# A change to a kernel

A Trainium2 kernel in Tile for eight cores. Each change is traced through the code before it is run; then its result is given, and at the end why.

## The inputs

From the reference program:

~~~python
D_MODEL = 2048
BATCH = 1
SEQ = 256
DEPTH = 1
HEAD_DIM = 128
N_HEADS_TOTAL = D_MODEL // HEAD_DIM
N_HEADS_MOBA = N_HEADS_TOTAL // 2
N_HEADS_SB = N_HEADS_TOTAL - N_HEADS_MOBA
W_MOBA = N_HEADS_MOBA * HEAD_DIM
W_SB = N_HEADS_SB * HEAD_DIM
D_MIX = W_MOBA + W_SB
D_FF = -(-8 * D_MODEL // (3 * 256)) * 256
MOBA_BLOCK = 256
MOBA_TOPK = 3
MOBA_Q_CHUNK = 32
SB_Q_BLOCK = 128
ROPE_THETA = 500000.0
ROT_DIM = HEAD_DIM // 4
RMS_EPS = 1e-6
FFN_RES_SCALE = 0.5
kernel_name = "hybrid_moba_stickbreaking_macaron_block"
_drawn_inputs = setup_float32
def setup_float32(seed: int = 0) -> dict:
    key = jax.random.key(0)
    ks = jax.random.split(key, 20)
    def w(k, shape, fan_in):
        return jax.random.normal(k, shape, jnp.float32) * (fan_in ** -0.5)
    def gain(k, n):
        return 1.0 + 0.02 * jax.random.normal(k, (DEPTH, n), jnp.float32)
    return {
        "x": jax.random.normal(ks[0], (BATCH, SEQ, D_MODEL), jnp.float32),
        "ffn1_pre_g": gain(ks[1], D_MODEL),
        "ffn1_w_gate": w(ks[2], (DEPTH, D_MODEL, D_FF), D_MODEL),
        "ffn1_w_up": w(ks[3], (DEPTH, D_MODEL, D_FF), D_MODEL),
        "ffn1_w_down": w(ks[4], (DEPTH, D_FF, D_MODEL), D_FF),
        "ffn1_post_g": gain(ks[5], D_MODEL),
        "mix_pre_g": gain(ks[6], D_MODEL),
        "w_in": w(ks[7], (DEPTH, D_MODEL, 3 * D_MIX), D_MODEL),
        "moba_out_g": gain(ks[8], W_MOBA),
        "sb_out_g": gain(ks[9], W_SB),
        "w_out": w(ks[10], (DEPTH, D_MIX, D_MODEL), D_MIX),
        "mix_post_g": gain(ks[11], D_MODEL),
        "ffn2_pre_g": gain(ks[12], D_MODEL),
        "ffn2_w_gate": w(ks[13], (DEPTH, D_MODEL, D_FF), D_MODEL),
        "ffn2_w_up": w(ks[14], (DEPTH, D_MODEL, D_FF), D_MODEL),
        "ffn2_w_down": w(ks[15], (DEPTH, D_FF, D_MODEL), D_FF),
        "ffn2_post_g": gain(ks[16], D_MODEL),
    }
def setup_float32(seed=0):
    import zlib
    import numpy as np
    out = dict(_drawn_inputs(seed))
    spreads = {}
    factors = {'ffn1_pre_g': 3.313,
     'ffn1_post_g': 4.795,
     'mix_pre_g': 2.767,
     'moba_out_g': 24.58,
     'sb_out_g': 23.548,
     'mix_post_g': 11.931,
     'ffn2_pre_g': 20.59,
     'ffn2_post_g': 36.637}
    for name, (base, spread) in spreads.items():
        noise = np.random.default_rng([zlib.crc32(name.encode()), seed]).standard_normal(out[name].shape)
        drawn = base * np.exp(spread * noise) if base else spread * noise
        out[name] = __import__('jax').numpy.asarray(drawn.astype(out[name].dtype))
    for name, factor in factors.items():
        out[name] = (out[name] * factor).astype(out[name].dtype)
    return out
def setup_inputs():
    return {k: jnp.asarray(v).astype(jnp.bfloat16) for k, v in setup_float32(0).items()}
~~~

## The kernel

This version passes the check below.

~~~python
from contextlib import ExitStack
import numpy as np
from concourse import mybir
from concourse.masks import make_identity
import concourse.bass as bass
BF = mybir.dt.bfloat16
F32 = mybir.dt.float32
AF = mybir.ActivationFunctionType
ALU = mybir.AluOpType
AX = mybir.AxisListType
EPS = 1e-6
NEG = -1.0e30
def input_shard_spec():
    c = ("core_a", "core_b", "hbm")
    return {
        "ffn1_w_gate": (None, None, c),
        "ffn1_w_up": (None, None, c),
        "ffn1_w_down": (None, c, None),
        "ffn2_w_gate": (None, None, c),
        "ffn2_w_up": (None, None, c),
        "ffn2_w_down": (None, None, c),
        "w_out": (None, None, c),
        "ffn1_post_g": (None, c),
        "mix_post_g": (None, c),
        "ffn2_post_g": (None, c),
    }
def _tables():
    import ml_dtypes
    bf = ml_dtypes.bfloat16
    i = np.arange(128)
    tb = np.zeros((2, 128, 3, 128), np.float32)
    for ty in range(2):
        if ty == 0:
            mz = np.where(i[:, None] <= i[None, :], 0.0, NEG)
        else:
            mz = np.where(i[:, None] < i[None, :], 0.0, NEG)
            tb[ty, :, 2] = np.where(i[:, None] >= i[None, :], -1.0, 0.0)
        tb[ty, :, 0] = mz
        tb[ty, :, 1] = mz.T
    inv = 500000.0 ** (-np.arange(0, 32, 2, dtype=np.float32) / 32)
    ang = np.arange(256, dtype=np.float32)[:, None] * inv[None, :].astype(np.float32)
    cos, sin = np.cos(ang), np.sin(ang)
    rt = np.zeros((2, 128, 130), np.float32)
    for ty in range(2):
        cs, sn = (cos, sin) if ty == 0 else (np.ones_like(cos), np.zeros_like(sin))
        for h in range(2):
            sl = slice(h * 128, (h + 1) * 128)
            rt[ty, :, h * 64:(h + 1) * 64] = np.concatenate([cs[sl], cs[sl], -sn[sl], sn[sl]], axis=1)
        rt[ty, :, 128 + ty] = 1.0
    return tb.reshape(2, 128, 384).astype(bf), rt
GROUPS = [(256, 448), (0, 256)]
TILES = {2: (0, 0), 3: (0, 128), 4: (0, 256), 5: (0, 384), 0: (1, 0), 1: (1, 128)}
ORD = [(t, r) for t in (2, 3, 4) for r in range(8)] + [(5, r) for r in range(4)] + [(t, r) for t in (0, 1) for r in range(8)]
def kernel(tc, ins, outs):
    nc = tc.nc
    out = outs[0]
    x = ins["x"]
    RG = [list(range(8))]
    tbn, rtn = _tables()
    tb_d = nc.inline_tensor(tbn, name="tb_c")
    rt_d = nc.inline_tensor(rtn, name="rt_c")
    pid = nc.sync.partition_id()
    why = "the partition id is in range(8)"
    ty = nc.s_assert_within(pid >> 2, 0, 1, skip_runtime_bounds_check_because=why)
    hp = nc.s_assert_within(pid & 3, 0, 3, skip_runtime_bounds_check_because=why)
    base = nc.s_assert_within(pid * 256 + ty * 2048, 0, 3840, skip_runtime_bounds_check_because=why)
    sync_dep = mybir.DependencyInfo(mybir.DependencyClass.Sync, mybir.DependencyReason.DATA)
    E = mybir.EngineType
    with ExitStack() as st:
        sb = st.enter_context(tc.sbuf_pool(name="sb", bufs=1))
        wk = st.enter_context(tc.sbuf_pool(name="wk", bufs=2))
        w1 = st.enter_context(tc.sbuf_pool(name="w1", bufs=1))
        pm = st.enter_context(tc.psum_pool(name="pm", bufs=4))
        ps = st.enter_context(tc.psum_pool(name="ps", bufs=4))
        def smt(shape, dt=F32):
            return ps.tile(shape, dt, name="sm", tag="sm")
        def mmt(shape):
            return pm.tile(shape, F32, name="mm", tag="mm")
        a_all = [sb.tile([128, 8, 256], BF, name=f"a_all{t}") for t in range(5)]
        a_rem = sb.tile([64, 8, 256], BF, name="a_rem")
        xgd = [sb.tile([128, 8, 256], BF, name=f"xgd{h}") for h in range(2)]
        o_all = [a_all[0], a_all[1]]
        y_all = [a_all[2], a_all[3]]
        SN = ("y", "x1", "o", "w", "x2", "z")
        S = {(n, h): sb.tile([128, 128], F32, name=f"S{n}{h}") for n in SN for h in range(2)}
        ident = sb.tile([128, 128], BF, name="ident")
        make_identity(nc, ident[:])
        for t_ in S.values():
            nc.gpsimd.memset(t_[:], 0.0)
        cc = st.enter_context(tc.collective(
            replica_groups=RG, shared_outs=[t_[:] for t_ in a_all + [a_rem] + xgd + list(S.values())], sems=32))
        sems = iter(cc.sems)
        st.enter_context(tc.manual_schedule(engines={E.PE, E.Activation, E.DVE, E.Pool, E.SP}))
        m8 = sb.tile([128, 16, 256], BF, name="m8")
        xt = m8[:].rearrange("p (a r) f -> p a r f", a=2)
        xv = x[0].rearrange("(a p) (r f) -> p a r f", p=128, r=8)
        flight = []
        def load(o, i, kb, limit=1100):
            d = nc.sync.dma_start(out=o, in_=i)
            tot = 0
            for p, k in reversed(flight):
                tot += k
                if tot >= limit:
                    tc.add_manual_dep(d.ins, p.ins.name, sync_dep, reason="few loads in flight")
                    break
            flight.append((d, kb))
            return d
        G = sb.tile([128, 128], BF, name="G")
        nc.vector.memset(G[:], 0.0)
        G2 = sb.tile([128, 128], BF, name="G2")
        nc.vector.memset(G2[:], 0.0)
        sel = sb.tile([128, 2, 128], F32, name="sel")
        nc.vector.memset(sel[:], 0.0)
        nc.vector.memset(sel[0:8, 1], 1.0 / 1024)
        nc.vector.memset(sel[0:4, 1], 0.0)
        nc.vector.memset(sel[0:4, 0], 1.0 / 1024)
        nc.scalar.dma_start(out=G[0:16, :], in_=ins["ffn1_pre_g"][0].rearrange("(c p) -> c p", p=128))
        for o, n, nm in ((32, 2, "ffn1_post_g"), (64, 2, "mix_post_g")):
            nc.gpsimd.dma_start(out=G[o:o + n, :], in_=ins[nm][0].rearrange("(c p) -> c p", p=128))
        g2row = sb.tile([128, 256], BF, name="g2row")
        nc.gpsimd.dma_start(out=g2row[:], in_=ins["ffn2_post_g"][0:1, :].broadcast_to([128, 256]))
        nc.scalar.preload_act_table_set("natural_log_exp_and_others")
        identF_ = sb.tile([128, 128], F32, name="identF")
        identF = identF_[:]
        nc.vector.tensor_copy(identF, ident[:])
        onesF = sb.tile([128, 128], F32, name="onesF")
        nc.vector.memset(onesF[:], 1.0)
        onesB = sb.tile([128, 128], BF, name="onesB")
        nc.vector.memset(onesB[:], 1.0)
        c1 = sb.tile([128, 128], F32, name="c1")
        nc.vector.memset(c1[:], 4.0 / 2048)
        c2 = sb.tile([128, 128], F32, name="c2")
        nc.vector.memset(c2[:], 1.0 / 2048)
        epsc = sb.tile([128, 2], F32, name="epsc")
        nc.vector.memset(epsc[:, 0:1], EPS)
        nc.vector.memset(epsc[:, 1:2], 4 * EPS)
        def rsqrt(o, i, n, k=0, scale=1.0):
            l = w1.tile([128, 256], F32, name="lnt")
            nc.scalar.activation(l[:, 0:n], i, AF.Ln, scale=scale, bias=epsc[:, k:k + 1])
            nc.scalar.activation(o, l[:, 0:n], AF.Exp, scale=-0.5)
        def ag(d, a, pat="R p f -> S p R f", how="repeat"):
            s = next(sems)
            inc = cc.remote_dma_broadcast_einops(d, a, remote_sem=s, **{how: pat})
            cc.wait_inc(s, inc, acquire=[d])
        def ag_row(key, row):
            ag(S[key][0:8, :], row[:], "R p f -> S (R p) f")
        def mm(o, l, r, start, stop):
            nc.tensor.matmul(o, l, r, start=start, stop=stop, skip_group_check=True)
        rem_copies = {1: [], 2: []}
        xo_tok = sb.tile([128, 2, 256], BF, name="xo_tok")
        tb = sb.tile([128, 3, 128], BF, name="tb")
        rt = sb.tile([128, 130], F32, name="rt")
        def load_small():
            load(xo_tok[:], x[0].rearrange("(a p) f -> p a f", p=128)[:, :, bass.ds(pid * 256, 256)], 128, 9999)
            for o, nm in ((34, "mix_pre_g"), (66, "ffn2_pre_g")):
                load(G[o:o + 2, :], ins[nm][0, bass.ds(pid * 256, 256)].rearrange("(c p) -> c p", p=128), 1, 9999)
            for j, nm in enumerate(("moba_out_g", "sb_out_g")):
                load(G[36 + 2 * j:38 + 2 * j, :], ins[nm][0, bass.ds(hp * 256, 256)].rearrange("(c p) -> c p", p=128), 1, 9999)
            load(tb[:], tb_d[bass.ds(ty, 1), :, :].rearrange("o p (a b) -> p (o a) b", a=3), 96, 9999)
            load(rt[:], rt_d[bass.ds(ty, 1), :, :].rearrange("o p a -> p (o a)"), 65, 9999)
        def load_gu(f):
            W = {}
            for g, (c0, wid) in enumerate(GROUPS):
                for kp in range(4):
                    w = sb.tile([128, 4, 2, wid], BF, tag=f"w{g}{kp}", name=f"w{f}{g}{kp}")
                    if f == 1 and g == 0:
                        load(xt[:, :, 2 * kp:2 * kp + 2], xv[:, :, 2 * kp:2 * kp + 2], 256, 9999)
                    for j, nm in enumerate(("gate", "up")):
                        src = ins[f"ffn{f}_w_{nm}"][0].rearrange("(k p) f -> p k f", p=128)
                        if f == 1:
                            load(w[:, :, j, :], src[:, 4 * kp:4 * kp + 4, c0:c0 + wid], wid, 9999)
                        else:
                            n = 2 if g == 0 else 4
                            for k in range(0, 4, n):
                                load(w[:, k:k + n, j, :], src[:, 4 * kp + k:4 * kp + k + n, c0:c0 + wid], wid * n // 4, 430)
                    W[g, kp] = w
                    if f == 1 and g == 0 and kp == 2:
                        load_small()
                    if g == 0:
                        wr = sb.tile([128, 4, 2, 64], BF, tag=f"wr{kp}", name=f"wr{f}{kp}")
                        rem_copies[f].append((wr, w))
                        W[5, kp] = wr
            return W
        def copy_rem(f, kp):
            wr, w = rem_copies[f][kp]
            nc.vector.tensor_copy(wr[:, :, 0, :], w[:, :, 0, 384:448])
            nc.gpsimd.tensor_copy(wr[:, :, 1, :], w[:, :, 1, 384:448])
        def load_down1():
            src = ins["ffn1_w_down"][0]
            D = {}
            for t in (2, 3, 4, 5, 0, 1):
                n = 64 if t == 5 else 128
                w = sb.tile([128, 2048], BF, tag=f"wd{t}", name=f"wd1{t}")
                if t == 5:
                    nc.gpsimd.memset(w[64:128, :], 0.0)
                load(w[0:n], src[t * 128 if t < 5 else 640:(t * 128 if t < 5 else 640) + n, :], 4 * n)
                D[t] = w
            return D
        def load_down2():
            src = ins["ffn2_w_down"][0].rearrange("(r q) f -> r q f", r=8)
            D = {}
            for t in (2, 3, 4, 5, 0, 1):
                if t == 5:
                    w = sb.tile([128, 4, 256], BF, tag="wd5", name="wd25")
                    rem = src[:, 640:704, :].rearrange("(i two) p f -> two p i f", two=2)
                    for two in range(2):
                        load(w[64 * two:64 * two + 64], rem[two], 128)
                else:
                    w = sb.tile([128, 8, 256], BF, tag=f"wd{t}", name=f"wd2{t}")
                    load(w[:], src[:, t * 128:t * 128 + 128, :].rearrange("r p f -> p r f"), 512)
                D[t] = w
            return D
        W1 = load_gu(1)
        g1 = sb.tile([128, 16], F32, name="g1")
        xg = [sb.tile([128, 4, 256], BF, name=f"xg{i}") for i in range(4)]
        ss0 = sb.tile([128, 2, 4], F32, name="ss0")
        def x_piece(i):
            tp = smt([128, 4, 256], BF)
            for c in range(4):
                for h in range(2):
                    nc.tensor.transpose(tp[:, c, h * 128:(h + 1) * 128],
                                        xt[:, h, 2 * i + c // 2, (c % 2) * 128:(c % 2) * 128 + 128], ident[:])
            if i == 0:
                gps = smt([128, 128], BF)
                nc.tensor.transpose(gps[:, 0:16], G[0:16, :], ident[0:16, 0:16])
                nc.vector.tensor_copy(g1[:], gps[:, 0:16])
            nc.vector.tensor_tensor(out=xg[i][:, 0:3], in0=tp[:, 0:3],
                                    in1=g1[:, 4 * i:4 * i + 3].unsqueeze(2).broadcast_to([128, 3, 256]), op=ALU.mult)
            nc.scalar.activation(xg[i][:, 3, :], tp[:, 3, :], AF.Copy, scale=g1[:, 4 * i + 3:4 * i + 4])
            copy_rem(1, i)
            for h in range(2):
                jk = w1.tile([128, 2, 256], BF, name="jk0")
                nc.scalar.activation(jk[:], xt[:, h, 2 * i:2 * i + 2], AF.Square, accum_out=ss0[:, h, i:i + 1])
        def gu_mm(W, bank, t, c, j, rhs, sl, start, stop):
            g, off = TILES[t]
            if t == 5:
                mm(bank[:, 0, sl], W[5, c // 4][:, c % 4, :, :].rearrange("p a b -> p (a b)"), rhs, start, stop)
            else:
                mm(bank[:, j, sl], W[g, c // 4][:, c % 4, j, off:off + 128], rhs, start, stop)
        def gu_evac(bank, t, R, send=True):
            n = 64 if t == 5 else 128
            gs = wk.tile([128, 256], F32, name="gs", tag="yg")
            us = wk.tile([128, 256], F32, name="us", tag="yn")
            e = wk.tile([128, 256], F32, name="e", tag="xn")
            a = sb.tile([128, 256], BF, name="a_send", tag=f"a_send{t}")
            nc.vector.tensor_tensor(out=gs[:n], in0=bank[:n, 0, :], in1=R[:n], op=ALU.mult)
            nc.scalar.activation(e[:n], gs[:n], AF.Silu)
            if t == 5:
                nc.vector.tensor_tensor(out=us[:n], in0=bank[64:128, 0, :], in1=R[64:128], op=ALU.mult)
            else:
                nc.vector.tensor_tensor(out=us[:n], in0=bank[:, 1, :], in1=R[:], op=ALU.mult)
            nc.vector.tensor_tensor(out=a[:n], in0=us[:n], in1=e[:n], op=ALU.mult)
            if not send:
                if t == 5:
                    nc.gpsimd.memset(a[64:128], 0.0)
            elif t == 5:
                ag(a_rem[:], a[:64])
            else:
                ag(a_all[t][:], a[:])
            return a
        def pack_rem(f):
            ar = sb.tile([128, 4, 256], BF, tag="ar", name=f"ar{f}")
            v = a_rem[:].rearrange("p (i two) f -> two p i f", two=2)
            for two in range(2):
                nc.vector.tensor_copy(ar[64 * two:64 * two + 64], v[two])
            return ar
        R0 = sb.tile([128, 256], F32, name="R0")
        banks = {t: mmt([128, 2, 256]) for t in (2, 3, 4, 5)}
        full = slice(0, 256)
        def g0(c):
            rhs = xg[c // 4][:, c % 4, :]
            for j in range(2):
                for t in (2, 3, 4):
                    gu_mm(W1, banks[t], t, c, j, rhs, full, c == 0 and j == 0, c == 15)
            gu_mm(W1, banks[5], 5, c, 0, rhs, full, c == 0, c == 15)
        x_piece(0)
        for i in range(4):
            g0(4 * i)
            g0(4 * i + 1)
            if i < 3:
                x_piece(i + 1)
            else:
                break
            g0(4 * i + 2)
            g0(4 * i + 3)
        gps = smt([128, 128], BF)
        nc.tensor.transpose(gps[:], G[:], ident[:])
        gT = sb.tile([128, 128], F32, name="gT")
        nc.vector.tensor_copy(gT[:], gps[:])
        gp1, gm, gpm, g2 = gT[:, 32:34], gT[:, 34:36], gT[:, 64:66], gT[:, 66:68]
        xo = [sb.tile([128, 2, 128], F32, name=f"xo{h}") for h in range(2)]
        tp = smt([128, 2, 2, 128], BF)
        for h in range(2):
            for j in range(2):
                nc.tensor.transpose(tp[:, h, j, :], xo_tok[:, h, j * 128:(j + 1) * 128], ident[:])
            nc.vector.tensor_copy(xo[h][:], tp[:, h])
        colM, colS = rt[:, 128:129], rt[:, 129:130]
        gout = sb.tile([128, 2], F32, name="gout")
        nc.vector.tensor_scalar(gout[:], gT[:, 36:38], colM, None, op0=ALU.mult)
        nc.vector.scalar_tensor_tensor(out=gout[:], in0=gT[:, 38:40], scalar=colS, in1=gout[:], op0=ALU.mult, op1=ALU.add)
        flags = sb.tile([128, 2, 128], BF, name="flags")
        nc.vector.tensor_scalar(flags[:, 0], onesB[:], colM, None, op0=ALU.mult)
        nc.vector.tensor_scalar(flags[:, 1], onesB[:], colS, -1.0, op0=ALU.mult, op1=ALU.mult)
        rope = rt[:, 0:128].rearrange("p (h f) -> p h f", h=2)
        MBz = tb[:, 0:1, :].broadcast_to([128, 2, 128])
        MBq, nTri, nOne, fOne = tb[:, 1, :], tb[:, 2, :], flags[:, 1], flags[:, 0]
        g0(14)
        g0(15)
        ssum = sb.tile([128, 2], F32, name="ssum")
        rs0 = sb.tile([128, 2], F32, name="rs0")
        nc.vector.tensor_reduce(out=ssum[:], in_=ss0[:], axis=AX.X, op=ALU.add)
        rsqrt(rs0[:], ssum[:], 2, 0, 1.0 / 2048)
        nc.scalar.preload_act_table_set("silu_and_others")
        dg = sb.tile([128, 2, 128], F32, name="dg")
        for h in range(2):
            nc.vector.tensor_scalar(dg[:, h, :], identF, rs0[:, h:h + 1], None, op0=ALU.mult)
        rp = smt([128, 256])
        mm(rp[:], onesF[:], dg[:].rearrange("p a b -> p (a b)"), True, True)
        nc.vector.tensor_copy(R0[:], rp[:])
        D1 = load_down1()
        wv = ins["w_in"][0].rearrange("(k p) f -> p k f", p=128)
        win = []
        for kp in range(4):
            w = sb.tile([128, 4, 3, 256], BF, name=f"win{kp}")
            for s_ in range(3):
                load(w[:, :, s_, :], wv[:, 4 * kp:4 * kp + 4, bass.ds(base + s_ * 1024, 256)], 256)
            win.append(w)
        for j in range(4):
            load(m8[:, 4 * j:4 * j + 4], ins["w_out"][0].rearrange("(k p) f -> p k f", p=128)[:, 4 * j:4 * j + 4], 256, 430)
        wo = m8
        acts = {}
        for t in (2, 3, 4, 5):
            acts[t] = gu_evac(banks[t], t, R0, False)
        def g1_tile(t):
            b = smt([128, 2, 256])
            for j in range(2):
                for c in range(16):
                    gu_mm(W1, b, t, c, j, xg[c // 4][:, c % 4, :], full, c == 0, c == 15)
            acts[t] = gu_evac(b, t, R0, False)
        g1_tile(0)
        g1_tile(1)
        def col(g, n=128):
            return g.unsqueeze(2).broadcast_to([128, 2, n])
        def row_step(key, sq):
            p = smt([128, 128])
            for ft in range(2):
                mm(p[:], onesB[:], sq[:, ft, :], ft == 0, ft == 1)
            row = sb.tile([1, 128], F32, tag=f"row{key[1]}", name="row")
            nc.scalar.activation(row[:], p[0:1, :], AF.Copy)
            ag_row(key, row)
        def sum_chain(h, *args):
            y = smt([128, 2, 128])
            for r in range(8):
                mm(y[:].rearrange("p a b -> p (a b)"), ident[:], y_all[h][:, r, :], r == 0, r == 7)
            yield from norm_chain(h, y[:], *args)
        def norm_chain(h, y, n1, n2, gain, gnext, cst, k):
            sq = wk.tile([128, 2, 128], BF, name="sqs", tag="sqs")
            yg = wk.tile([128, 2, 128], F32, name="yg", tag="yg")
            yn = wk.tile([128, 2, 128], F32, name="yn", tag="yn")
            xn = wk.tile([128, 2, 128], F32, name="xn", tag="xn")
            nc.scalar.activation(sq[:], y, AF.Square)
            nc.vector.tensor_tensor(out=yg[:], in0=y, in1=col(gain), op=ALU.mult)
            nc.vector.tensor_tensor(out=yn[:], in0=yg[:], in1=col(gnext), op=ALU.mult)
            nc.vector.tensor_tensor(out=xn[:], in0=xo[h][:], in1=col(gnext), op=ALU.mult)
            yield
            row_step((n1, h), sq)
            yield
            p = smt([128, 128])
            mm(p[:], cst[:], S[n1, h][:], True, True)
            R = wk.tile([128, 128], F32, name="Rn")
            rsqrt(R[:], p[:], 128, k)
            Rb = R[:].unsqueeze(1).broadcast_to([128, 2, 128])
            xs = sb.tile([128, 2, 128], BF, tag=f"xs{h}", name=f"xs{n1}{h}")
            nc.vector.tensor_tensor(out=yn[:], in0=yn[:], in1=Rb, op=ALU.mult)
            nc.vector.tensor_tensor(out=xs[:], in0=yn[:], in1=xn[:], op=ALU.add)
            ag(xgd[h][:], xs[:].rearrange("p a b -> p (a b)"))
            nc.vector.tensor_tensor(out=yg[:], in0=yg[:], in1=Rb, op=ALU.mult)
            nc.vector.tensor_tensor(out=xo[h][:], in0=xo[h][:], in1=yg[:], op=ALU.add)
            sq2 = wk.tile([128, 2, 128], BF, name="sqs", tag="sqs")
            nc.scalar.activation(sq2[:], xo[h][:], AF.Square)
            yield
            row_step((n2, h), sq2)
        def run(gen, at):
            n = 0
            for n, _ in enumerate(gen):
                for c in at.get(n, ()):
                    next(c, None)
        def down1(h):
            yp = sb.tile([128, 2048], BF, tag=f"w1{h}", name=f"yp{h}")
            for b in range(4):
                y = mmt([128, 4, 128])
                for n, t in enumerate((2, 3, 4, 5, 0, 1)):
                    for c in range(4):
                        mm(y[:, c, :], D1[t][:, (4 * b + c) * 128:(4 * b + c + 1) * 128],
                           acts[t][:, h * 128:(h + 1) * 128], n == 0 and c == 0, n == 5)
                    yield
                o, i = yp[:, b * 512:(b + 1) * 512], y[:].rearrange("p a b -> p (a b)")
                if b % 2 == 0:
                    nc.vector.tensor_copy(o, i)
                else:
                    nc.scalar.activation(o, i, AF.Copy)
            ag(y_all[h][:], yp[:], "R p (S f) -> S p R f", "rearrange")
        run(down1(0), {})
        nc.scalar.preload_act_table_set("natural_log_exp_and_others")
        cA = sum_chain(0, "y", "x1", gp1, gm, c1, 1)
        run(down1(1), {11: [cA], 15: [cA]})
        next(cA)
        cB = sum_chain(1, "y", "x1", gp1, gm, c1, 1)
        W2 = load_gu(2)
        qkT = [sb.tile([128, 4, 128], BF, name=f"qkT{h}") for h in range(2)]
        vs = [sb.tile([128, 256], BF, name=f"vs{h}") for h in range(2)]
        rs1 = [sb.tile([128, 2], F32, name=f"rs1{h}") for h in range(2)]
        def qkv(h, qk, v):
            for part in range(2):
                for c in range(16):
                    lhs = xgd[h][:].rearrange("p r (a b) -> p (r a) b", a=2)[:, c, :]
                    w = win[c // 4]
                    if part == 0:
                        mm(qk[:].rearrange("p a b -> p (a b)"), lhs, w[:, c % 4, 0:2, :].rearrange("p a b -> p (a b)"), c == 0, c == 15)
                    else:
                        mm(v[:], lhs, w[:, c % 4, 2, :], c == 0, c == 15)
                    yield
        def attn_chain(h, qk, v):
            r = rs1[h]
            sp_ = smt([128, 1])
            mm(sp_[:], S["x1", h][:], c2[:, 0:1], True, True)
            rsqrt(r[:, 0:1], sp_[:], 1)
            nc.vector.tensor_scalar(r[:, 1:2], r[:, 0:1], 128.0 ** -0.25, None, op0=ALU.mult)
            yield
            b = w1.tile([128, 4, 128], BF, name="qkb")
            t1 = w1.tile([128, 4, 32], F32, name="t1")
            t2 = w1.tile([128, 4, 32], F32, name="t2")
            nc.scalar.activation(b[:], qk[:], AF.Copy, scale=r[:, 1:2])
            nc.vector.tensor_tensor(out=t1[:], in0=b[:, :, 0:32], in1=rope[:, h:h + 1, 0:32].broadcast_to([128, 4, 32]), op=ALU.mult)
            nc.vector.tensor_tensor(out=t2[:, :, 0:16], in0=b[:, :, 16:32], in1=rope[:, h:h + 1, 32:48].broadcast_to([128, 4, 16]), op=ALU.mult)
            nc.vector.tensor_tensor(out=t2[:, :, 16:32], in0=b[:, :, 0:16], in1=rope[:, h:h + 1, 48:64].broadcast_to([128, 4, 16]), op=ALU.mult)
            nc.vector.tensor_tensor(out=b[:, :, 0:32], in0=t1[:], in1=t2[:], op=ALU.add)
            yield
            tp = smt([128, 4, 128], BF)
            for j in range(4):
                nc.tensor.transpose(tp[:, j, :], b[:, j, :], ident[:])
            nc.vector.tensor_copy(qkT[h][:], tp[:])
            yield
            nk = h + 1
            Q = qkT[h]
            Z = smt([128, nk, 256])
            for kt in range(nk):
                for hd in range(2):
                    mm(Z[:, kt, hd * 128:(hd + 1) * 128], qkT[kt][:, 2 + hd, :], Q[:, hd, :], kt == 0 and hd == 0, False)
            mm(Z[:, h, :].rearrange("p (a b) -> p a b", a=2), ident[:], MBz, False, True)
            Sc = smt([128, 2, nk * 128])
            for hd in range(2):
                for kt in range(nk):
                    mm(Sc[:, hd, kt * 128:(kt + 1) * 128], Q[:, hd, :], qkT[kt][:, 2 + hd, :], hd == 0 and kt == 0, False)
                mm(Sc[:, hd, h * 128:(h + 1) * 128], ident[:], MBq, False, True)
            e = wk.tile([128, nk, 256], F32, name="zab", tag="zab")
            nc.scalar.activation(e[:], Z[:], AF.Abs)
            nc.scalar.activation(e[:], e[:], AF.Exp, scale=-1.0)
            nc.scalar.activation(e[:], e[:], AF.Ln, bias=1.0)
            m = wk.tile([128, 2], F32, name="mx")
            nc.vector.tensor_reduce(out=m[:], in_=Sc[:], axis=AX.X, op=ALU.max)
            dm = wk.tile([128, 2, 128], BF, name="dm")
            for hd in range(2):
                nc.vector.tensor_scalar(dm[:, hd, :], ident[:], m[:, hd:hd + 1], -1.0, op0=ALU.mult, op1=ALU.mult)
            sp = w1.tile([128, nk, 256], F32, name="spl", tag="spl")
            s1 = w1.tile([128, nk, 256], BF, name="sph", tag="sph")
            s2 = w1.tile([128, nk, 256], BF, name="spw", tag="spw")
            nc.vector.scalar_tensor_tensor(out=sp[:], in0=Z[:], scalar=0.0, in1=e[:], op0=ALU.max, op1=ALU.add)
            nc.vector.tensor_copy(s1[:], sp[:])
            nc.vector.tensor_tensor(out=s2[:], in0=sp[:], in1=s1[:], op=ALU.subtract)
            yield
            nc.scalar.activation(vs[h][:], v[:], AF.Copy, scale=r[:, 0:1])
            for kt in range(nk):
                mm(Z[:, kt, :], fOne, dm[:].rearrange("p a b -> p (a b)"), False, False)
                for n, s_ in enumerate((s1, s2)):
                    mm(Z[:, kt, :], nTri, s_[:, kt, :], False, kt == h and n == 1)
                    if kt < h:
                        mm(Z[:, kt, :], nOne, s_[:, h, :], False, n == 1)
            aT = w1.tile([128, nk, 256], BF, name="aT", tag="aT")
            nc.scalar.activation(aT[:], Z[:], AF.Exp)
            yield
            D = smt([128, 256])
            for kt in range(nk):
                mm(D[:], fOne, aT[:, kt, :], kt == 0, kt == h)
            O = smt([128, 2, 128])
            for hd in range(2):
                for kt in range(nk):
                    mm(O[:, hd, :], vs[kt][:, hd * 128:(hd + 1) * 128], aT[:, kt, hd * 128:(hd + 1) * 128], kt == 0, kt == h)
            rd = wk.tile([128, 256], F32, name="rd", tag="rd")
            nc.scalar.activation(rd[:], D[:], AF.Ln, bias=colS)
            nc.scalar.activation(rd[:], rd[:], AF.Exp, scale=-1.0)
            og = sb.tile([128, 2, 128], BF, name=f"og{h}")
            for hd in range(2):
                nc.vector.scalar_tensor_tensor(out=og[:, hd], in0=O[:, hd], scalar=gout[:, hd:hd + 1],
                                               in1=rd[:, hd * 128:(hd + 1) * 128], op0=ALU.mult, op1=ALU.mult)
            ag(o_all[h][:], og[:].rearrange("p a b -> p (a b)"))
            o = w1.tile([128, 2, 128], F32, name="ob")
            osq = wk.tile([128, 2, 128], BF, name="sqs", tag="sqs")
            nc.vector.tensor_tensor(out=o[:], in0=O[:], in1=rd[:].rearrange("p (a b) -> p a b", a=2), op=ALU.mult)
            nc.scalar.activation(osq[:], o[:], AF.Square)
            yield
            row_step(("o", h), osq)
        def w_out(h, P):
            for ft in range(2):
                for g in range(2):
                    for n in range(8):
                        c = g * 8 + n
                        mm(P[:, g, ft, :], wo[:, c, ft * 128:(ft + 1) * 128],
                           o_all[h][:, c // 2, (c % 2) * 128:(c % 2) * 128 + 128], n == 0, n == 7)
            rp_ = smt([128, 2, 128])
            for g in range(2):
                mm(rp_[:, g, :], sel[:, g, :], S["o", h][:], True, True)
            R = wk.tile([128, 2, 128], F32, name="Rab", tag="rd")
            rsqrt(R[:].rearrange("p a b -> p (a b)"), rp_[:].rearrange("p a b -> p (a b)"), 256)
            w = wk.tile([128, 2, 2, 128], F32, name="zab", tag="zab")
            nc.vector.tensor_tensor(out=w[:], in0=P[:], in1=R[:].unsqueeze(2).broadcast_to([128, 2, 2, 128]), op=ALU.mult)
            nc.vector.tensor_tensor(out=w[:, 0], in0=w[:, 0], in1=w[:, 1], op=ALU.add)
            return w[:, 0]
        qkA, vA = mmt([128, 4, 128]), mmt([128, 256])
        tA = attn_chain(0, qkA, vA)
        run(qkv(0, qkA, vA), {0: [cA], 2: [cB], 4: [cB], 8: [cB], 12: [tA], 15: [tA], 20: [cB], 27: [tA], 31: [tA]})
        qkB, vB = mmt([128, 4, 128]), mmt([128, 256])
        tB = attn_chain(1, qkB, vB)
        run(qkv(1, qkB, vB), {7: [tA], 9: [tB, tA], 13: [tA], 15: [tB], 28: [tB], 31: [tB]})
        PA = mmt([128, 2, 2, 128])
        wA = w_out(0, PA)
        cA = norm_chain(0, wA, "w", "x2", gpm, g2, c2, 0)
        next(tB)
        next(cA)
        next(cA)
        next(tB)
        next(cA)
        next(tB, None)
        for kp in range(4):
            copy_rem(2, kp)
        next(cA, None)
        wB = w_out(1, mmt([128, 2, 2, 128]))
        cB = norm_chain(1, wB, "w", "x2", gpm, g2, c2, 0)
        next(cB)
        R2 = sb.tile([128, 256], F32, name="R2")
        def norm2(h):
            p = smt([128, 128])
            mm(p[:], c2[:], S["x2", h][:], True, True)
            rsqrt(R2[:, h * 128:(h + 1) * 128], p[:], 128)
        def gu_half(bank, t, h):
            for j in range(1 if t == 5 else 2):
                for c in range(16):
                    rhs = xgd[h][:].rearrange("p r (a b) -> p (r a) b", a=2)[:, c, :]
                    gu_mm(W2, bank, t, c, j, rhs, slice(h * 128, h * 128 + 128), c == 0, c == 15)
                    yield
        FIRST = (2, 3, 4, 5)
        banks = {t: mmt([128, 2, 256]) for t in FIRST}
        run(gu_half(banks[2], 2, 0), {3: [cB], 20: [cB]})
        run(gu_half(banks[3], 3, 0), {20: [cB]})
        norm2(0)
        for t in FIRST[2:]:
            run(gu_half(banks[t], t, 0), {})
        xh = sb.tile([128, 2, 2, 128], BF, name="xh")
        for h in range(2):
            nc.vector.tensor_copy(xh[:, h], xo[h][:])
        run(gu_half(banks[2], 2, 1), {})
        norm2(1)
        nc.scalar.preload_act_table_set("silu_and_others")
        for t in FIRST:
            if t != 2:
                run(gu_half(banks[t], t, 1), {})
            gu_evac(banks[t], t, R2)
        D2 = load_down2()
        for t in (0, 1):
            b = smt([128, 2, 256])
            for h in range(2):
                run(gu_half(b, t, h), {})
            gu_evac(b, t, R2)
            if t == 0:
                ar2 = pack_rem(2)
                tp = smt([128, 2, 256], BF)
                for h in range(2):
                    for j in range(2):
                        nc.tensor.transpose(tp[:, h, j * 128:(j + 1) * 128], xh[:, h, j, :], ident[:])
                x2t = sb.tile([128, 2, 256], F32, name="x2t")
                nc.vector.tensor_copy(x2t[:], tp[:])
        nc.scalar.preload_act_table_set("natural_log_exp_and_others")
        def down_tok(h, z):
            for n, (t, r) in enumerate(ORD):
                src = ar2 if t == 5 else a_all[t]
                mm(z[:], src[:, r, h * 128:(h + 1) * 128], D2[t][:, r, :], n == 0, n == 43)
                yield
        def out_chain(h, z):
            zf = wk.tile([128, 1], F32, name="zf")
            jk = w1.tile([128, 256], BF, name="jk")
            zg = w1.tile([128, 256], F32, name="zg")
            nc.scalar.activation(jk[:], z[:], AF.Square, accum_out=zf[:])
            nc.vector.tensor_tensor(out=zg[:], in0=z[:], in1=g2row[:], op=ALU.mult)
            yield
            p = smt([128, 128])
            mm(p[:], zf[:].broadcast_to([128, 128]), identF, True, True)
            row = sb.tile([1, 128], F32, tag=f"row{h}", name="row")
            nc.scalar.activation(row[:], p[0:1, :], AF.Copy)
            ag_row(("z", h), row)
            yield
            p = smt([128, 1])
            mm(p[:], S["z", h][:], c1[:, 0:1], True, True)
            s = wk.tile([128, 1], F32, name="fs")
            rsqrt(s[:], p[:], 1, 1)
            fo = sb.tile([128, 256], BF, name=f"fo{h}")
            nc.vector.scalar_tensor_tensor(out=fo[:], in0=zg[:], scalar=s[:], in1=x2t[:, h, :], op0=ALU.mult, op1=ALU.add)
            ag(xgd[h][:], fo[:])
            nc.sync.dma_start(out=out[0, h * 128:(h + 1) * 128, :].rearrange("p (r f) -> p r f", r=8), in_=xgd[h][:])
        z0, z1 = mmt([128, 256]), mmt([128, 256])
        run(down_tok(0, z0), {})
        cA = out_chain(0, z0)
        next(cA)
        run(down_tok(1, z1), {7: [cA], 25: [cA]})
        next(cA, None)
        cB = out_chain(1, z1)
        for _ in range(3):
            next(cB, None)
        next(cB, None)
~~~

## The check

Each version is built for the chip and then run in the instruction-level simulator with its race detector on. The run must end, and the outputs must be finite and agree with the reference within bounds. A version can fail by a data race, a semaphore race, a deadlock, NaN or inf, wrong values, a read of memory that it has not written, or a refusal by the build. The simulator fills memory that was never written with NaN and refuses most reads of bytes that still belong to an earlier tile. Tile gives a tile its slot at its first write; tiles of one tag take their slots in the order in which the code first writes them, while other ready work may be reordered; a deadlock over slots is found when the kernel is built.

## Change 1, to the kernel above

~~~diff
--- before.py
+++ after.py
@@ -204,10 +204,11 @@
                     w = sb.tile([128, 4, 256], BF, tag="wd5", name="wd25")
                     rem = src[:, 640:704, :].rearrange("(i two) p f -> two p i f", two=2)
                     for two in range(2):
-                        load(w[64 * two:64 * two + 64], rem[two], 128)
+                        load(w[64 * two:64 * two + 64], rem[two], 128, 300)
                 else:
                     w = sb.tile([128, 8, 256], BF, tag=f"wd{t}", name=f"wd2{t}")
-                    load(w[:], src[:, t * 128:t * 128 + 128, :].rearrange("r p f -> p r f"), 512)
+                    for r in (0, 4):
+                        load(w[:, r:r + 4], src[r:r + 4, t * 128:t * 128 + 128, :].rearrange("r p f -> p r f"), 256, 300)
                 D[t] = w
             return D
         W1 = load_gu(1)
@@ -323,7 +324,7 @@
         for kp in range(4):
             w = sb.tile([128, 4, 3, 256], BF, name=f"win{kp}")
             for s_ in range(3):
-                load(w[:, :, s_, :], wv[:, 4 * kp:4 * kp + 4, bass.ds(base + s_ * 1024, 256)], 256)
+                load(w[:, :, s_, :], wv[:, 4 * kp:4 * kp + 4, bass.ds(base + s_ * 1024, 256)], 256, 430)
             win.append(w)
         for j in range(4):
             load(m8[:, 4 * j:4 * j + 4], ins["w_out"][0].rearrange("(k p) f -> p k f", p=128)[:, 4 * j:4 * j + 4], 256, 430)
@@ -331,14 +332,23 @@
         acts = {}
         for t in (2, 3, 4, 5):
             acts[t] = gu_evac(banks[t], t, R0, False)
-        def g1_tile(t):
-            b = smt([128, 2, 256])
+        for t in (0, 1):
+            acts[t] = sb.tile([128, 256], BF, name="a_send", tag=f"a_send{t}")
+        def g1_half(t, h):
+            b = smt([128, 2, 128])
+            sl = slice(h * 128, h * 128 + 128)
             for j in range(2):
                 for c in range(16):
-                    gu_mm(W1, b, t, c, j, xg[c // 4][:, c % 4, :], full, c == 0, c == 15)
-            acts[t] = gu_evac(b, t, R0, False)
-        g1_tile(0)
-        g1_tile(1)
+                    gu_mm(W1, b, t, c, j, xg[c // 4][:, c % 4, sl], slice(0, 128), c == 0, c == 15)
+            gs = wk.tile([128, 128], F32, name="gs", tag="yg")
+            us = wk.tile([128, 128], F32, name="us", tag="yn")
+            e = wk.tile([128, 128], F32, name="e", tag="xn")
+            nc.vector.tensor_tensor(out=gs[:], in0=b[:, 0], in1=R0[:, sl], op=ALU.mult)
+            nc.scalar.activation(e[:], gs[:], AF.Silu)
+            nc.vector.tensor_tensor(out=us[:], in0=b[:, 1], in1=R0[:, sl], op=ALU.mult)
+            nc.vector.tensor_tensor(out=acts[t][:, sl], in0=us[:], in1=e[:], op=ALU.mult)
+        for t in (0, 1):
+            g1_half(t, 0)
         def col(g, n=128):
             return g.unsqueeze(2).broadcast_to([128, 2, n])
         def row_step(key, sq):
@@ -386,25 +396,36 @@
                 for c in at.get(n, ()):
                     next(c, None)
         def down1(h):
-            yp = sb.tile([128, 2048], BF, tag=f"w1{h}", name=f"yp{h}")
-            for b in range(4):
-                y = mmt([128, 4, 128])
-                for n, t in enumerate((2, 3, 4, 5, 0, 1)):
-                    for c in range(4):
-                        mm(y[:, c, :], D1[t][:, (4 * b + c) * 128:(4 * b + c + 1) * 128],
-                           acts[t][:, h * 128:(h + 1) * 128], n == 0 and c == 0, n == 5)
-                    yield
-                o, i = yp[:, b * 512:(b + 1) * 512], y[:].rearrange("p a b -> p (a b)")
+            yp = sb.tile([128, 2048], BF, tag=f"w0{h}", name=f"yp{h}")
+            y = [mmt([128, 4, 128]) for _ in range(4)]
+            def prod(n, t, b):
+                for c in range(4):
+                    mm(y[b][:, c, :], D1[t][:, (4 * b + c) * 128:(4 * b + c + 1) * 128],
+                       acts[t][:, h * 128:(h + 1) * 128], n == 0 and c == 0, n == 5)
+            def evac(b):
+                o, i = yp[:, b * 512:(b + 1) * 512], y[b][:].rearrange("p a b -> p (a b)")
                 if b % 2 == 0:
                     nc.vector.tensor_copy(o, i)
                 else:
                     nc.scalar.activation(o, i, AF.Copy)
+            seq = list(enumerate((2, 3, 4, 5, 0, 1)))
+            if h == 0:
+                order = [(n, t, b) for n, t in seq[:4] for b in range(4)] + [(n, t, b) for b in range(4) for n, t in seq[4:]]
+            else:
+                order = [(n, t, b) for b in range(4) for n, t in seq]
+            for n, t, b in order:
+                prod(n, t, b)
+                yield
+                if n == 5:
+                    evac(b)
             ag(y_all[h][:], yp[:], "R p (S f) -> S p R f", "rearrange")
         run(down1(0), {})
+        for t in (0, 1):
+            g1_half(t, 1)
         nc.scalar.preload_act_table_set("natural_log_exp_and_others")
         cA = sum_chain(0, "y", "x1", gp1, gm, c1, 1)
-        run(down1(1), {11: [cA], 15: [cA]})
         next(cA)
+        run(down1(1), {4: [cA], 13: [cA], 21: [cA]})
         cB = sum_chain(1, "y", "x1", gp1, gm, c1, 1)
         W2 = load_gu(2)
         qkT = [sb.tile([128, 4, 128], BF, name=f"qkT{h}") for h in range(2)]
@@ -518,7 +539,7 @@
             return w[:, 0]
         qkA, vA = mmt([128, 4, 128]), mmt([128, 256])
         tA = attn_chain(0, qkA, vA)
-        run(qkv(0, qkA, vA), {0: [cA], 2: [cB], 4: [cB], 8: [cB], 12: [tA], 15: [tA], 20: [cB], 27: [tA], 31: [tA]})
+        run(qkv(0, qkA, vA), {5: [tA], 9: [cB], 14: [cB], 15: [tA], 26: [cB], 31: [tA]})
         qkB, vB = mmt([128, 4, 128]), mmt([128, 256])
         tB = attn_chain(1, qkB, vB)
         run(qkv(1, qkB, vB), {7: [tA], 9: [tB, tA], 13: [tA], 15: [tB], 28: [tB], 31: [tB]})
~~~

### Trace

1. Hunks in order.
 - `load_down2`: `wd5` loads get limit 300; the other `wd{t}` tiles load as two 4-row pieces.
 - `win` loads: limit 430 instead of 1100.
 - `g1_tile` becomes `g1_half(t, h)`: `sm` banks of [128,2,128], `acts[0]` and `acts[1]` (tags `a_send0`, `a_send1`) filled by column halves, tags `yg`, `yn`, `xn`.
 - `down1`: `yp` moves from tag `w1{h}` to `w0{h}`; four `mm` banks are open at once; the order is new.
 - Calls around it: `g1_half(t, 1)` after `down1(0)`; `cA` stepped once before `down1(1)` and at 4, 13, 21.
 - The `qkv(0)` interleaving table is rewritten for `tA` and `cB`; `cA` is gone from it.

2. `load_down2`. `w[:, r:r + 4]` is [128,4,256]; `src[r:r + 4, t*128:...]` rearranged is [128,4,256], for r = 0 and 4. All 8 rows are covered. Limits only add dependencies on earlier loads in `flight`, so no cycle arises. The `win` hunk is the same kind: each load of 256 depends on the one two before it (256+256 ≥ 430).

3. `g1_half`: does the second j spoil the first? Both halves of `b` lie in one bank. At j=1, c=0 the start flag clears the bank's bits, but j=0 has already accumulated through c=15. The Trainium skill's PSUM page says first_mm clears bits, not data, so `b[:, 0]` stays. The destination slice is `slice(0, 128)` and the rhs is `xg[...][:, c % 4, sl]`, both 128 wide. `R0[:, sl]` matches.

4. Are `acts[0]` and `acts[1]` written before `down1` reads them? `down1(0)` reads `acts[t][:, 0:128]`, written by `g1_half(t, 0)`. `down1(1)` reads columns 128:256, written by `g1_half(t, 1)` between the two runs. All 256 columns have a writer under the same tile.

5. `yp` on `w00`/`w01`. Tag sequence: `W1[0,0]`, `yp0`, then the `W2` tile. Group 0 weights are last read by `g0(15)` and `copy_rem(1, i)`, both earlier in the code. Group 1 (`w10`...) is still needed by `g1_half(t, 1)`, so the new tag avoids a slot that is freed only after it. The tile holds 4*2*448*2 = 7168 bytes per partition and `yp` needs 4096. `load_gu(2)` comes after both `ag` calls, so it waits on work ahead of it.

6. Four open banks in `down1`. The `mm` tag has 4 slots; the four gate/up banks are read out by `gu_evac` before. For h=0 the first 16 entries are n=0..3 with b=0..3 inside; each bank's first matmul (n=0, c=0) carries start, and c=1..3 find clear bits and overwrite. The tail is (4,0),(5,1) for each b, then `evac(b)`. For h=1 the order is bank by bank, 6 each, 24 yields. Each bank receives 6 products.

7. `cA`'s steps. `sum_chain` plus `norm_chain` has three yields, so four `next` calls finish it: products, `row_step((n1, h), sq)`, norm and `ag(xgd[h])`, `row_step((n2, h), sq2)`. New calls: one before the run, then 4, 13, 21: four. `S["x1", 0]` is filled before `tA` first reads it at qkv trip 5.

8. `cB`'s steps. The old table had 2, 4, 8, 20: four. The new one has `9: [cB], 14: [cB], 26: [cB]`: three. Is a fourth made elsewhere? The `qkv(1)` table holds only `tA` and `tB`; the next mention is `cB = norm_chain(1, wB, ...)`, which drops the old generator. So `cB` stops at its third yield, after `ag(xgd[1])`. `row_step(("x1", 1), sq2)` is never issued.

9. `tA`'s steps. `attn_chain` has six yields and needs seven calls. Old: 12, 15, 27, 31, then 7, 9, 13: seven. New: 5, 15, 31, then 7, 9, 13: six. The sixth ends after `osq`, so `row_step(("o", 0), osq)` is never issued either. Its earlier steps still fall late enough: rope at 15 follows the last qk product at trip 15; `vs` is read from the finished `vA`.

10. What do the readers find? Both S tiles were cleared by `nc.gpsimd.memset(t_[:], 0.0)`, so these are written zeros, not unwritten memory, and no wait is left pending, because the wait is issued with the gather that was not emitted. The remaining `cc.sems` are simply taken by later calls. Neither a hang nor an unwritten read follows.

11. `tB` step 1: `sp_` from `S["x1", 1]` is 0, so `rsqrt` gives 1/sqrt(1e-6) = 1000. Proper value: x1 has rms about sqrt(1 + 2.4²) = 2.6 (`ffn1_post_g` 4.795 halved), hence about 0.38. Raw q, k entries are about 2.767*2.6 = 7.2; scaled by 1000*128^-0.25 = 297 they are about 2100. Scores of query tile 1 against key tile 1 are about sqrt(128)*2100² = 5e7, with row maxima near 1e8.

12. Does this stay finite? On MoBA cores the maximum is subtracted through `dm`, a bf16 tile. Rounding 1e8 to bf16 errs by up to about 2.6e5, in either direction. Where it rounds down, `Z` at the maximum stays positive by up to that amount, and `nc.scalar.activation(aT[:], Z[:], AF.Exp)` overflows to inf. Then `D` is inf, `rd` is exp(-ln D) = 0, and `O * rd` is inf*0, a NaN in `og`. On the stick-breaking cores `s1 + s2` leaves a residue near 1e8*2^-17, some hundreds, which can overflow too; `fOne` = 0 times inf is then NaN.

13. Path to the output: `og` is broadcast to `o_all[1]`, contracted by `w_out(1, ...)`, and enters `xo[1]` and the output rows of tokens 128:256. `S["o", 0]` = 0 alone would only give a finite wrong factor of 1000 in `w_out(0)`.

14. Weighing: tiles, banks and slots of the restructured FFN close. The lost steps of `cB` and `tA` are certain on every schedule. The zero `x1` statistic should blow up the scores of the second token half, with overflow in Exp and NaN in the output; finite wrong values is the runner-up.

Verdict before the run: it produces NaN or inf (chance of passing: 2 in 100).

### Result

The version produced NaN or inf.

~~~text
concourse.bass_interp.WorkerFailure: Worker process crashed during simulation: 1 (exit code 1), 2 (exit code 1), 3 (exit code 1), 4 (exit code 1), 5 (exit code 1), 6 (exit code 1), 7 (exit code 1), 8 (exit code 1)
Worker 1 raised bass_rust.NonfiniteError: dt.float32@sm_1175_set:[[512, 128], [1, 512]]_acted has 131 nonfinite elements, 0.19989013671875%
(The other workers' errors are in this exception's `raised`, and on stderr.)
~~~

## Trying a fix

Steps 8, 9 and 12 found it. A 512-wide fp32 `sm` tile passed to an activation fits `Z` with `nk` = 2; 131 of its 65536 results are nonfinite, likely in the final Exp. The rewritten `qkv(0)` table can regain one `cB` and one `tA` call.

~~~diff
--- before.py
+++ after.py
@@ -540,5 +540,5 @@
         qkA, vA = mmt([128, 4, 128]), mmt([128, 256])
         tA = attn_chain(0, qkA, vA)
-        run(qkv(0, qkA, vA), {5: [tA], 9: [cB], 14: [cB], 15: [tA], 26: [cB], 31: [tA]})
+        run(qkv(0, qkA, vA), {5: [tA], 9: [cB], 14: [cB], 15: [tA], 26: [cB], 27: [tA], 31: [cB, tA]})
         qkB, vB = mmt([128, 4, 128]), mmt([128, 256])
         tB = attn_chain(1, qkB, vB)
~~~

`cB` now gets four calls and sends `S["x1", 1]` at 31, before `tB` reads it at 9 of `qkv(1)`. `tA` gets seven, so `S["o", 0]` is sent before `w_out(0)`. In `sm`, the `cB` row tile precedes `Z` and `Sc`, so at most two slots stay held across steps, as in the passing kernel. The remaining risk is a fault in the restructured FFN that the crash hid; the count of banks and slots shows none. Chance of passing: 92 in 100.

The patched version passed the check.

The run confirms the patched version, with both added calls together; neither was run alone, and the patched version was not run on a chip. The patch cures the fault: `x1` and `o` statistics are sent again. It keeps the new FFN order and every entry of the rewritten table; with the added `tA` call at 27, the call at 31 becomes the fourth step of `tA` instead of the third. By the code, the `cB` call could also stand at another trip after 26, before `tB` first steps.

## Why change 1 failed

The deciding rule comes from the code: a generator emits only what `next` reaches, so one with n yields needs n + 1 calls to emit its last segment, and rebinding its name drops whatever is left. The same rule holds for the lost `tA` call. In the kernel before the change, `cB` at 2, 4, 8, 20 and seven `tA` calls protected these chains.

On a chip the broadcasts would be missing as well, so the second token half would be wrong: harm by the code, not run.

The trace in hindsight. Steps 8, 11 and 12 decided it: three `cB` calls, a zero statistic, overflow in Exp. The cause reached is the real one. Step 9's second fault, the lost `tA` call, is also real by the code, and the patched version does not have it; no run showed it alone.

Recounted: seven `tA` calls needed and six made; 297; 5e7; 2.6e5; all hold.

Step 2 is false in "each load of 256 depends on the one two before it": the first `win` load follows a `D1` load of 512, which alone passes 430, so it depends on the one immediately before.

The result reports a non-finite value in an activation on a tile that fits `Z`, likely at the final Exp, ahead of the `og` NaN of step 12, which was not reached. No step rested on left-out lines.

To carry over. When a change rewrites a table of trips that steps generators, count each generator's yields plus one against every `next` call up to the rebinding of its name or, as for `tA`, the end of the kernel. Then ask what the last segment writes, and check that the last call comes before the code that reads it.
